# A change to a kernel

A Trainium2 kernel in raw Bass. Each change is traced through the code before it is run; then its result is given, and at the end why.

## The inputs

From the reference program:

~~~python
D_MODEL = 1024
BATCH = 1
SEQ = 256
DEPTH = 2
CHUNK = 64
Q_BLOCK = 128
EPS = 1e-6
N_MOD = 6
MLA_HEADS = 8
MLA_NOPE = 64
MLA_ROPE = 32
MLA_V = 64
Q_LORA = 256
KV_LORA = 128
ROPE_BASE = 10000.0
SB_HEADS = 8
SB_HEAD_DIM = 64
MLA_WIDTH = MLA_HEADS * MLA_V
SB_WIDTH = SB_HEADS * SB_HEAD_DIM
MIX_WIDTH = MLA_WIDTH + SB_WIDTH
IN_COLS = Q_LORA + KV_LORA + MLA_ROPE + 3 * SB_WIDTH
SPLIT_POINTS = (Q_LORA, Q_LORA + KV_LORA, Q_LORA + KV_LORA + MLA_ROPE,
                Q_LORA + KV_LORA + MLA_ROPE + SB_WIDTH,
                Q_LORA + KV_LORA + MLA_ROPE + 2 * SB_WIDTH)
D_FF = 2560
N_EXPERTS = 8
TOP_K = 2
D_FF_EXPERT = 3584
N_DENSE = (DEPTH + 1) // 2
N_MOE = DEPTH // 2
kernel_name = 'hymba_mla_stickbreaking_moe_adaln_chunk_causal'
_drawn_inputs = setup_inputs
def setup_inputs(seed: int = 0) -> dict:
    key = jax.random.key(seed)
    ks = jax.random.split(key, 24)
    f32 = jnp.float32
    def nrm(k, shape, scale):
        return jax.random.normal(k, shape, f32) * scale
    def gain(k, shape):
        return 1.0 + 0.1 * jax.random.normal(k, shape, f32)
    offset = jax.random.randint(ks[2], (BATCH, 1), 0, 64) * CHUNK
    positions = (offset + jnp.arange(SEQ, dtype=jnp.int32)[None, :]).astype(jnp.int32)
    return {
        'x': nrm(ks[0], (BATCH, SEQ, D_MODEL), 1.0),
        'c': nrm(ks[1], (BATCH, D_MODEL), 1.0),
        'positions': positions,
        'w_ada': nrm(ks[3], (DEPTH, D_MODEL, N_MOD * D_MODEL), 0.5 * D_MODEL ** -0.5),
        'b_ada': nrm(ks[4], (DEPTH, N_MOD * D_MODEL), 0.02),
        'g_mix': gain(ks[5], (DEPTH, D_MODEL)),
        'g_ffn': gain(ks[6], (DEPTH, D_MODEL)),
        'w_in': nrm(ks[7], (DEPTH, D_MODEL, IN_COLS), D_MODEL ** -0.5),
        'g_q_lat': gain(ks[8], (DEPTH, Q_LORA)),
        'w_uq': nrm(ks[9], (DEPTH, Q_LORA, MLA_HEADS * (MLA_NOPE + MLA_ROPE)), Q_LORA ** -0.5),
        'g_kv_lat': gain(ks[10], (DEPTH, KV_LORA)),
        'w_ukv': nrm(ks[11], (DEPTH, KV_LORA, MLA_HEADS * (MLA_NOPE + MLA_V)), KV_LORA ** -0.5),
        'g_grp_mla': gain(ks[12], (DEPTH, MLA_WIDTH)),
        'g_grp_sb': gain(ks[13], (DEPTH, SB_WIDTH)),
        'w_out': nrm(ks[14], (DEPTH, MIX_WIDTH, D_MODEL), MIX_WIDTH ** -0.5),
        'w_ff_gate': nrm(ks[15], (N_DENSE, D_MODEL, D_FF), D_MODEL ** -0.5),
        'w_ff_up': nrm(ks[16], (N_DENSE, D_MODEL, D_FF), D_MODEL ** -0.5),
        'w_ff_down': nrm(ks[17], (N_DENSE, D_FF, D_MODEL), D_FF ** -0.5),
        'w_router': nrm(ks[18], (N_MOE, D_MODEL, N_EXPERTS), D_MODEL ** -0.5),
        'b_router': nrm(ks[19], (N_MOE, N_EXPERTS), 0.01),
        'w_ex_gate': nrm(ks[20], (N_MOE, N_EXPERTS, D_MODEL, D_FF_EXPERT), D_MODEL ** -0.5),
        'w_ex_up': nrm(ks[21], (N_MOE, N_EXPERTS, D_MODEL, D_FF_EXPERT), D_MODEL ** -0.5),
        'w_ex_down': nrm(ks[22], (N_MOE, N_EXPERTS, D_FF_EXPERT, D_MODEL), D_FF_EXPERT ** -0.5),
        'g_final': gain(ks[23], (D_MODEL,)),
    }
def setup_inputs(seed=0):
    import zlib
    import numpy as np
    out = dict(_drawn_inputs(seed))
    spreads = {}
    factors = {'g_q_lat': 3.918, 'b_router': 7.861}
    for name, (base, spread) in spreads.items():
        noise = np.random.default_rng([zlib.crc32(name.encode()), seed]).standard_normal(out[name].shape)
        drawn = base * np.exp(spread * noise) if base else spread * noise
        out[name] = __import__('jax').numpy.asarray(drawn.astype(out[name].dtype))
    for name, factor in factors.items():
        out[name] = (out[name] * factor).astype(out[name].dtype)
    return out
~~~

## The kernel

This version passes the check below. Parts that the changes do not touch are left out, as marked.

~~~python
# ... lines 1 to 3 stand in the diff
import concourse.bass as bass
from concourse import mybir
ALU = mybir.AluOpType
ACT = mybir.ActivationFunctionType
AX = mybir.AxisListType
F32 = mybir.dt.float32
F32R = mybir.dt.float32r
I32 = mybir.dt.int32
U32 = mybir.dt.uint32
P = 128
EPS = 1e-6
CHUNK = 64
MASKED = -1e30
ROPE_BASE = 10000.0
# ... lines 18 to 23 stand in the diff
ROUND = 12582912.0
PI_IN = 3.1415925
def trunk_kernel(nc, x_in, c_in, positions, w_ada, b_ada, g_mix, g_ffn, w_in, g_q_lat, w_uq, g_kv_lat,
                 w_ukv, g_grp_mla, g_grp_sb, w_out, w_ff_gate, w_ff_up, w_ff_down, w_router, b_router,
                 w_ex_gate, w_ex_up, w_ex_down, g_final, out):
    L, D, _ = w_ada.shape
    T = x_in.shape[1]
    G = T // P
    KD = D // P
# ... lines 33 to 40 left out
    FF = w_ff_gate.shape[2]
    E, FE = w_ex_gate.shape[1], w_ex_gate.shape[3]
    FC, EC = FF // 512, FE // 512
# ... lines 44 to 53 left out
        for half in range(2):
# ... lines 55 to 72 left out
    order = ffn_order(EC)
    ff_order = ffn_order(FC)
    chunks = [(0, c) for c in range(12)] + [(1, c) for c in (0, 1, 2, 3, 6, 7, 8, 9, 4, 5, 10, 11)]
    IN_FF = range(10, 20)
# ... lines 77 to 82 left out
    for l in range(L):
# ... lines 84 to 92 left out
        for half in range(2):
# ... lines 94 to 114 left out
        if l == 0:
            n_ff = len(stream)
            done = 2 * IN_FF.start
# ... lines 118 to 124 left out
    N0 = len(stream)
# ... lines 126 to 130 left out
    units_of = {use: [n for n, s in enumerate(stream) if s[3] == use] for use in counts}
    S0 = counts["split"]
    NU = len(order)
    at = {u: j for j, u in enumerate(order)}
# ... lines 135 to 140 stand in the diff
        def sem(name):
            return ctx.enter_context(nc.semaphore(name))
        bank = [ctx.enter_context(nc.psum_tensor(f"bank{i}", [P, 512], F32)) for i in range(8)]
        raw = sb("raw", [P, RAW, UNIT])
        w_hi = sb("w_hi", [P, SPLIT, UNIT], F32R)
        w_lo = sb("w_lo", [P, SPLIT, UNIT], F32R)
# ... lines 147 to 155 left out
        h_lo = sb("h_lo", [P, KD, T], F32R)
        ident = sb("ident", [P, P])
        ones = sb("ones", [P, P])
        from_here = sb("from_here", [P, P])
# ... lines 160 to 165 stand in the diff
        mod = sb("mod", [P, L, 2, 2, KD])
        modt = sb("modt", [P, 2, KD])
        squares = sb("squares", [P, 4])
# ... lines 169 to 171 left out
        ring_sum = sb("ring_sum", [P, 2, 512])
# ... lines 173 to 206 left out
        norm_only.close()
        ff_sum = sb("ff_sum", [P, len(IN_FF), 512], where=ffn)
        ffn.close()
        moe = ExitStack()
# ... lines 211 to 219 stand in the diff
        acc = sb("acc", [P, G, D], where=moe)
        sel = sb("sel", [P, G, P], where=moe)
        sel_t = sb("sel_t", [P, T], F32R, where=moe)
        logits = sb("logits", [P, G, E], where=moe)
        logits_t = e_act[0:E, 0:T]
        top = sb("top", [P, G, 8], where=moe)
        topi = sb("topi", [P, G, 8], U32, where=moe)
        topf = sb("topf", [P, G, 8], where=moe)
        hot = sb("hot", [P, G, 2, E], where=moe)
# ... lines 229 to 235 stand in the diff
        full_i = sb("full_i", [P, 1], I32, where=moe)
        moe.close()
        pre = ExitStack()
        rows1 = sb("rows1", [P, P], where=pre)
# ... lines 240 to 248 left out
        unit_in = [sem(f"unit_in{i}") for i in range(RAW)]
        small_in = sem("small_in"); pos_in = sem("pos_in"); x_in_s = sem("x_in_s")
        bias_in = sem("bias_in"); router_in = sem("router_in"); final_in = sem("final_in")
        hi_done = sem("hi_done"); lo_done = sem("lo_done")
        split_used = sem("split_used"); plain_used = sem("plain_used")
# ... lines 254 to 260 left out
        cs_ready = sem("cs_ready"); w_done = sem("w_done"); stick_done = sem("stick_done"); pv_done = sem("pv_done")
        osb_done = sem("osb_done")
        latn_done = sem("latn_done"); lat_tp = sem("lat_tp"); latt_done = sem("latt_done")
        kv_act = sem("kv_act"); qtok_done = sem("qtok_done"); vmla_done = sem("vmla_done"); qkrot_done = sem("qkrot_done")
        qk_tp = sem("qk_tp"); qt_act = sem("qt_act"); qt_dve = sem("qt_dve")
        s_ready = sem("s_ready"); max_done = sem("max_done"); p_done = sem("p_done"); p_tp = sem("p_tp")
        pt_done = sem("pt_done"); mpv_done = sem("mpv_done"); omla_done = sem("omla_done")
        quarter_done = sem("quarter_done"); x_done = sem("x_done")
# ... lines 269 to 275 stand in the diff
        e_tp = sem("e_tp"); ehi_done = sem("ehi_done"); elo_done = sem("elo_done")
        ye_done = sem("ye_done"); yl_done = sem("yl_done"); sc_ready = sem("sc_ready"); acc_done = sem("acc_done")
        acc_zero = sem("acc_zero"); ye_end = sem("ye_end"); yl_end = sem("yl_end"); sc_end = sem("sc_end")
        acc_end = sem("acc_end"); fin_acc = sem("fin_acc"); fin_x = sem("fin_x"); fin_y = sem("fin_y")
        out_done = sem("out_done")
        act_own = sem("act_own"); dve_own = sem("dve_own"); pool_own = sem("pool_own")
        ONE_LAYER = 3
        block = ctx.enter_context(nc.Block())
        def unit_view(n):
            _, k, cols, _ = stream[n]
# ... lines 286 to 289 left out
        def _(sp):
# ... lines 291 to 311 left out
            for n in range(2, N0):
                if n == 10:
                    for part, t in ((2, gate_m), (5, gate_f)):
                        sp.dma_start(t[:, :], bias(0, part)).then_inc(bias_in, 16)
                if n == n_ff + 8:
                    sp.wait_ge(x_done, 4)
                    sp.dma_start(gate_m[:, :], bias(1, 2)).then_inc(bias_in, 16)
                if n == n_second + RAW + 1:
# ... lines 320 to 329 stand in the diff
                        dst = raw[:, slot, :].rearrange("p (k n) -> p k n", k=2)
                    else:
                        w = w_ex_gate if kind == "gate" else w_ex_up
                        src = w[0, bass.ds(e, 1), half * 512:(half + 1) * 512, c * 512:(c + 1) * 512].rearrange(
                            "o (k p) n -> p (o k) n", p=P)
                        dst = raw[:, slot, :].rearrange("p (k n) -> p k n", k=4)
                    sp.dma_start(dst, src).then_inc(unit_in[slot], 16)
            sp.dma_start(final_gain[:, :], g_final.rearrange("(o d) -> o d", o=1).to_broadcast([P, D])).then_inc(final_in, 16)
            sp.dma_start(wr[:, :, :], w_router[0].rearrange("(k p) e -> p k e", p=P)).then_inc(router_in, 16)
            sp.dma_start(br[:, :], b_router[0:1, :].to_broadcast([P, E])).then_inc(router_in, 16)
# ... lines 340 to 352 stand in the diff
            sp.wait_ge(out_done, 16 * G)
        @block.gpsimd
        def _(pool):
            n = 0
            for t in (ident, from_here, before, chunked, strict, ones, slot_no):
                if t is slot_no:
                    pool.iota(t[:, :], pattern=[[1, P]], base=0, channel_multiplier=0,
                              allow_small_or_imprecise_dtypes=True).then_inc(pool_own, 1)
# ... lines 361 to 367 left out
            pool.wait_ge(pool_own, n)
            pool.affine_select(out=ident[:, :], in_=ident[:, :], compare_op=ALU.not_equal, fill=1.0, base=0,
                               pattern=[[-1, P]], channel_multiplier=1).then_inc(consts, 1)
            pool.affine_select(out=from_here[:, :], in_=from_here[:, :], compare_op=ALU.is_ge, fill=0.0, base=0,
                               pattern=[[-1, P]], channel_multiplier=1).then_inc(consts, 1)
            pool.affine_select(out=before[:, :], in_=before[:, :], compare_op=ALU.is_gt, fill=0.0, base=0,
                               pattern=[[1, P]], channel_multiplier=-1).then_inc(consts, 1)
# ... lines 375 to 380 stand in the diff
        def _(act_e):
            own = [0]
            def link(ins):
                ins.then_inc(act_own, 1)
                own[0] += 1
                act_e.wait_ge(act_own, own[0])
            def hi(s):
                n = units_of["split"][s]
                words = stream[n][1] * stream[n][2]
# ... lines 390 to 409 left out
            for l in range(L):
# ... lines 411 to 531 left out
                if l == 0:
                    for j, (kind, c, half) in enumerate(ff_order):
                        if j >= FF_FIRST:
                            hi(s); s += 1
                        if (kind, half) == ("up", 1):
                            act_e.wait_ge(split_used, ends["gate", c])
                            if c > 0:
                                act_e.wait_ge(a_done, 2 * c)
                            for i in range(2):
                                act_e.activation(act[:, 2 * i:2 * i + 2, :], bank[i][:, :].rearrange("p (k t) -> p k t", t=T),
                                                 ACT.Silu).then_inc(silu_done, 1)
            act_e.wait_ge(rd_done, 1)
            act_e.activation(tw[:, :, 1], tw[:, :, 0], ACT.Exp).then_inc(re_done, 1)
# ... lines 545 to 594 stand in the diff
            act_e.preload_act_table_set(EXP_LN)
            for g in range(G):
                act_e.wait_ge(fin_x, 2 * g + 2)
# ... lines 598 to 600 left out
        def _(dve):
            own = [0]
            def link(ins):
                ins.then_inc(dve_own, 1)
                own[0] += 1
                dve.wait_ge(dve_own, own[0])
            def lo(s):
                n = units_of["split"][s]
                words = stream[n][1] * stream[n][2]
# ... lines 610 to 920 left out
            for g in range(G):
                ins = dve.max_index(topi[:, g, :], top[:, g, :], logits[:, g, :])
# ... lines 923 to 927 left out
            for g in range(G):
                for i in range(2):
                    ins = dve.tensor_scalar(hot[:, g, i, :], slot_no[:, 0:E], topf[:, g, i:i + 1], None, ALU.is_equal)
# ... lines 931 to 933 left out
            dve.tensor_tensor(chosen[:, :, :], hot[:, :, 0, :], hot[:, :, 1, :], ALU.add).then_inc(ch_done, 1)
# ... lines 935 to 937 left out
            link(dve.tensor_tensor(tw[:, :, 3], tw[:, :, 1], tw[:, :, 2], ALU.mult))
            for g in range(G):
                link(dve.tensor_scalar(comb[:, g, :], hot[:, g, 0, :], tw[:, g, 2:3], None, ALU.mult))
                link(dve.scalar_tensor_tensor(out=comb[:, g, :], in0=hot[:, g, 1, :], scalar=tw[:, g, 3:4],
# ... lines 942 to 955 stand in the diff
            def add_rows(i, done):
                g, half = i // 2, i % 2
# ... lines 958 to 1031 stand in the diff
            gb = gate_f[:, :].rearrange("p (o d) -> p o d", o=1).to_broadcast([P, G, D])
            dve.tensor_tensor(acc[:, :, :], acc[:, :, :], gb, ALU.mult).then_inc(fin_acc, 1)
            dve.wait_ge(fin_acc, 1)
            dve.tensor_tensor(x[:, :, :], x[:, :, :], acc[:, :, :], ALU.add).then_inc(fin_acc, 1)
# ... lines 1036 to 1039 left out
            for i in range(4):
                g, half = i // 2, i % 2
                cs = slice(half * 512, (half + 1) * 512)
# ... lines 1043 to 1054 left out
        def _(pe):
# ... lines 1056 to 1137 left out
            for l in range(L):
# ... lines 1139 to 1288 left out
                if l == 0:
                    for c in range(FC + 1):
# ... lines 1291 to 1297 left out
                        if c > 0:
                            pe.wait_ge(a_done, 2 * c)
                            cc = c - 1
                            for pair in range(2):
# ... lines 1302 to 1306 left out
                                for half in range(2):
                                    for g in range(G):
                                        for k in range(2):
                                            kk = 2 * pair + k
                                            cs = slice(half * 512, (half + 1) * 512)
# ... lines 1312 to 1328 left out
            o = lambda i: bank[5][:, i * E:(i + 1) * E]
            mm(o(0), before[:, :], chosen[:, 0, :], start=True, stop=True, skip_group_check=True)
            mm(o(1), before[:, :], chosen[:, 1, :], start=False, stop=False, skip_group_check=True)
# ... lines 1332 to 1346 stand in the diff
            def scatter(i, done):
                g, half = i // 2, i % 2
                for part in (ye_hi, ye_lo):
# ... lines 1350 to 1384 stand in the diff
                            cs = slice(half * 512, (half + 1) * 512)
                            last = product(bank[4 + half][:, :], e_hi[:, c % 2, kk, :], e_lo[:, c % 2, kk, :],
                                           wh[:, k, cs], wl[:, k, cs], c == 0 and kk == 0, c == EC - 1 and kk == 3)
# ... lines 1388 to 1406 stand in the diff
                        if c == EC - 1:
# ... lines 1408 to 1424 stand in the diff
            for i in range(4):
                if i >= 2:
                    pe.wait_ge(acc_end, i - 1)
# ... lines 1428 to 1431 left out
def kernel(**inputs):
# ... lines 1433 to 1440 left out
    shape = inputs["x"].shape
# ... lines 1442 to 1445 left out
~~~

## The check

Each version is built for the chip and then run in the instruction-level simulator with its race detector on. The run must end, and the outputs must be finite and agree with the reference within bounds. A version can fail by a data race, a semaphore race, a deadlock, NaN or inf, wrong values, a read of memory that it has not written, or a refusal by the build. The simulator fills memory that was never written with NaN and refuses most reads of bytes that still belong to an earlier tile.

## Change 1, to the kernel above

~~~diff
--- before.py
+++ after.py
@@ -1,3 +1,4 @@
+import math
 from contextlib import ExitStack
 from itertools import islice
 import numpy as np
@@ -18,6 +19,7 @@
 EXP_LN = "natural_log_exp_and_others"
 ABSENT = 4096.0
 RAW = 7
+HALF = 64
 SPLIT = 3
 UNIT = 2048
 TURN = (6.28125, float(np.float32(0.0019350051879882812)), float(2 * np.pi - 6.28125 - 0.0019350051879882812))
@@ -135,6 +137,8 @@
     def sb_heads(i):
         return [i, i + 2, i + 4, i + 6] if i < 2 else [4 * ((i - 2) // 2) + (i - 2) % 2 + a for a in (0, 2)]
     assert NU % RAW == 0 and NU % SPLIT == 0
+    SMALL = E // 2
+    COLS = 6
     with ExitStack() as ctx:
         def sb(name, shape, dt=F32, where=None):
             return (where or ctx).enter_context(nc.sbuf_tensor(name, shape, dt))
@@ -160,6 +164,7 @@
         before = sb("before", [P, P])
         strict = sb("strict", [P, T])
         chunked = sb("chunked", [P, T])
+        fold = sb("fold", [P, HALF])
         slot_no = sb("slot_no", [P, P])
         cols1 = sb("cols1", [P, P])
         cols2 = sb("cols2", [P, 32])
@@ -211,9 +216,15 @@
         hfm = sb("hfm", [P, KD, T], where=moe)
         e_act = sb("e_act", [P, 512], where=moe)
         e_hi = sb("e_hi", [P, 2, 4, P], F32R, where=moe)
+        in_small = ExitStack()
+        u_pre = sb("u_pre", [P, 512], where=in_small)
+        in_small.close()
         e_lo = sb("e_lo", [P, 2, 4, P], F32R, where=moe)
         hgf = sb("hgf", [P, KD, P], where=moe)
         hg_hi = sb("hg_hi", [P, KD, P], F32R, where=moe)
+        in_small = ExitStack()
+        f_act = sb("f_act", [P, 4, HALF], where=in_small)
+        in_small.close()
         hg_lo = sb("hg_lo", [P, KD, P], F32R, where=moe)
         ye_hi = sb("ye_hi", [P, D], F32R, where=moe)
         ye_lo = sb("ye_lo", [P, D], F32R, where=moe)
@@ -229,7 +240,8 @@
         tw = sb("tw", [P, G, 4], where=moe)
         chosen = sb("chosen", [P, G, E], where=moe)
         comb = sb("comb", [P, G, E], where=moe)
-        place = sb("place", [P, 2 * E + 1, 4], where=moe)
+        place = sb("place", [P, 2 * E + 1, COLS], where=moe)
+        order_i = sb("order_i", [P, E], I32, where=moe)
         now = sb("now", [P, 4], where=moe)
         w_before = sb("w_before", [P, G], where=moe)
         full = sb("full", [P, 1], where=moe)
@@ -269,7 +281,9 @@
         silu_done = sem("silu_done"); a_done = sem("a_done")
         lgt_ready = sem("lgt_ready"); lgt_done = sem("lgt_done"); lg_ready = sem("lg_ready")
         rd_done = sem("rd_done"); re_done = sem("re_done"); ch_done = sem("ch_done"); pos_ready = sem("pos_ready")
-        place_done = sem("place_done")
+        place_done = sem("place_done"); order_ready = sem("order_ready"); fold_ready = sem("fold_ready")
+        gate_kept = sem("gate_kept"); up_kept = sem("up_kept"); folded = sem("folded"); fsilu = sem("fsilu")
+        fact_done = sem("fact_done"); fhi_done = sem("fhi_done"); flo_done = sem("flo_done")
         sel_done = sem("sel_done"); hg_ready = sem("hg_ready"); hgf_done = sem("hgf_done"); hg_done = sem("hg_done")
         sw_tp = sem("sw_tp"); sw_done = sem("sw_done")
         esilu = sem("esilu"); ea_done = sem("ea_done")
@@ -320,10 +334,10 @@
                     sp.wait_ge(x_done, 8)
                     sp.dma_start(gate_f[:, :], bias(1, 5)).then_inc(bias_in, 16)
                 load(n)
-            def load_expert(q, e):
+            def load_expert(done, e):
                 for j, (kind, c, half) in enumerate(order):
                     slot = (N0 + j) % RAW
-                    sp.wait_ge(lo_done, q * NU + (S0 + j - RAW + 1))
+                    sp.wait_ge(lo_done, done + (S0 + j - RAW + 1))
                     if kind == "down":
                         r0 = c * 512 + half * 256
                         src = w_ex_down[0, bass.ds(e, 1), r0:r0 + 256, :].rearrange("o (k p) n -> p (o k) n", p=P)
@@ -340,13 +354,15 @@
             sp.wait_ge(plain_used, counts["pe"])
             sp.wait_ge(vec_used, counts["dve"])
             sp.wait_ge(lo_done, S0)
-            with sp.Fori(0, E) as q:
-                load_expert(q, q)
+            load_expert(0, 0)
+            sp.wait_ge(order_ready, 1)
+            with sp.Fori(1, E) as q:
+                load_expert(q * NU, sp.value_load(order_i[0:1, bass.ds(q, 1)], min_val=1, max_val=E - 1))
             sp.wait_ge(place_done, 1)
             more = sp.value_load(full_i[0:1, 0:1])
             with sp.If(more > P):
-                with sp.Fori(0, E) as e:
-                    load_expert(e + E, e)
+                with sp.Fori(0, E) as q:
+                    load_expert((q + E) * NU, sp.value_load(order_i[0:1, bass.ds(q, 1)], min_val=0, max_val=E - 1))
             for g in range(G):
                 sp.wait_ge(fin_y, g + 1)
                 sp.dma_start(out[0, g * P:(g + 1) * P, :], y[:, g, :]).then_inc(out_done, 16)
@@ -375,6 +391,11 @@
             pool.affine_select(out=strict[:, 0:P], in_=strict[:, 0:P], compare_op=ALU.is_gt, fill=MASKED, base=0,
                                pattern=[[1, P]], channel_multiplier=-1).then_inc(consts, 1)
             pool.memset(chunked[0:CHUNK, P + CHUNK:2 * P], MASKED).then_inc(consts, 1)
+            pool.memset(fold[:, :], 0.0).then_inc(pool_own, 1)
+            for i in range(2):
+                pool.wait_ge(pool_own, n + 1 + i)
+                pool.affine_select(out=fold[:, :], in_=fold[:, :], compare_op=ALU.not_equal, fill=1.0, base=-HALF * i,
+                                   pattern=[[-1, HALF]], channel_multiplier=1).then_inc(pool_own if i == 0 else fold_ready, 1)
             pool.wait_ge(x_done, 8 * L - 4)
             pool.memset(acc[:, :, :], 0.0).then_inc(acc_zero, 1)
         @block.scalar
@@ -545,50 +566,77 @@
             def evacuate_rows(done):
                 for i in range(2):
                     act_e.activation(ye_hi[:, i * 512:(i + 1) * 512], bank[4 + i][:, :], ACT.Copy).then_inc(done, 1)
-            def evacuate_gathered(q, half):
-                act_e.wait_ge(hg_ready, q * 2 + (half + 1))
+            def evacuate_gathered(N, half, cols):
+                act_e.wait_ge(hg_ready, N(2, half + 1))
                 for k in range(4 * half, 4 * half + 4):
-                    act_e.activation(hgf[:, k, :], bank[6 + k // 4][:, (k % 4) * P:(k % 4 + 1) * P], ACT.Identity,
+                    act_e.activation(hgf[:, k, 0:cols], bank[6 + k // 4][:, (k % 4) * P:(k % 4) * P + cols], ACT.Identity,
                                      bias=mod[:, 1, 1, 0, k:k + 1], scale=mod[:, 1, 1, 1, k:k + 1]).then_inc(hgf_done, 1)
-            def evacuate_selection(q):
-                act_e.wait_ge(sw_tp, q + 1)
+            def evacuate_selection(N):
+                act_e.wait_ge(sw_tp, N(1, 1))
                 act_e.activation(sel_t[:, :], bank[3][:, 0:T], ACT.Copy).then_inc(sw_done, 1)
-            def expert(q):
-                def hi_e(j):
-                    act_e.wait_ge(unit_in[(N0 + j) % RAW], q * (16 * NU // RAW) + 16 * ((N0 + j) // RAW + 1))
-                    act_e.wait_ge(split_used, q * NU + (S0 + j - SPLIT + 1))
-                    act_e.activation(w_hi[:, (S0 + j) % SPLIT, :], raw[:, (N0 + j) % RAW, :], ACT.Copy).then_inc(hi_done, 1)
+            def hi_of(N, j):
+                act_e.wait_ge(unit_in[(N0 + j) % RAW], N(16 * NU // RAW, 16 * ((N0 + j) // RAW + 1)))
+                act_e.wait_ge(split_used, N(NU, S0 + j - SPLIT + 1))
+                act_e.activation(w_hi[:, (S0 + j) % SPLIT, :], raw[:, (N0 + j) % RAW, :], ACT.Copy).then_inc(hi_done, 1)
+            def between_experts(N, j, cols):
+                if order[j] == ("gate", 0, 1):
+                    act_e.wait_ge(split_used, N(NU, S0))
+                    evacuate_rows(ye_done)
+                if order[j] == ("gate", 0, 0):
+                    evacuate_gathered(N, 0, cols)
+                    evacuate_gathered(N, 1, cols)
+                if order[j] == ("gate", 1, 0):
+                    evacuate_selection(N)
+            def large(N, M):
                 def silu(c):
-                    act_e.wait_ge(split_used, q * NU + (S0 + at["gate", c, 1] + 1))
+                    act_e.wait_ge(split_used, N(NU, S0 + at["gate", c, 1] + 1))
                     act_e.activation(e_act[:, :], bank[0][:, :], ACT.Silu).then_inc(esilu, 1)
                 def high_t(c):
-                    act_e.wait_ge(e_tp, q * EC + (c + 1))
+                    act_e.wait_ge(e_tp, M(EC, c + 1))
                     act_e.activation(e_hi[:, c % 2, :, :], bank[2][:, :].rearrange("p (k t) -> p k t", t=P),
                                      ACT.Copy).then_inc(ehi_done, 1)
                 for j, (kind, c, half) in enumerate(order):
-                    hi_e(j)
-                    if (kind, c, half) == ("gate", 0, 1):
-                        act_e.wait_ge(split_used, q * NU + S0)
-                        evacuate_rows(ye_done)
+                    hi_of(N, j)
+                    between_experts(N, j, P)
                     if (kind, half) == ("up", 1):
                         if c > 0:
                             high_t(c - 1)
                         silu(c)
-                    if (kind, c, half) == ("gate", 0, 0):
-                        evacuate_gathered(q, 0)
-                        evacuate_gathered(q, 1)
-                    if (kind, c, half) == ("gate", 1, 0):
-                        evacuate_selection(q)
                     if (kind, c, half) == ("down", EC - 1, 0):
                         high_t(EC - 1)
+            def small(N, M):
+                def keep_gate(c):
+                    act_e.wait_ge(split_used, N(NU, S0 + at["gate", c, 1] + 1))
+                    act_e.activation(e_act[:, :], bank[0][:, :], ACT.Copy).then_inc(gate_kept, 1)
+                def keep_up(c):
+                    act_e.wait_ge(split_used, N(NU, S0 + at["up", c, 1] + 1))
+                    act_e.activation(u_pre[:, :], bank[1][:, :], ACT.Copy).then_inc(up_kept, 1)
+                def silu_t(c):
+                    act_e.wait_ge(folded, M(EC, c + 1))
+                    act_e.activation(f_act[:, :, :], bank[2][:, 0:4 * HALF].rearrange("p (k t) -> p k t", t=HALF),
+                                     ACT.Silu).then_inc(fsilu, 1)
+                for j, (kind, c, half) in enumerate(order):
+                    hi_of(N, j)
+                    between_experts(N, j, HALF)
+                    if (kind, half) == ("up", 1):
+                        if c > 0:
+                            silu_t(c - 1)
+                        keep_gate(c)
+                    if (kind, c, half) == ("gate", 1, 1):
+                        keep_up(0)
+                    if (kind, half) == ("down", 1) and c + 1 < EC:
+                        keep_up(c + 1)
+                    if (kind, c, half) == ("down", EC - 1, 0):
+                        silu_t(EC - 1)
             act_e.preload_act_table(ACT.Silu)
-            with act_e.Fori(0, E) as q:
-                expert(q)
+            with act_e.Fori(0, SMALL) as p:
+                large(lambda per, n: p * (2 * per) + n, lambda per, n: p * per + n)
+                small(lambda per, n: p * (2 * per) + (per + n), lambda per, n: p * per + n)
             act_e.wait_ge(place_done, 1)
             more = act_e.value_load(full_i[0:1, 0:1])
             with act_e.If(more > P):
                 with act_e.Fori(E, 2 * E) as q:
-                    expert(q)
+                    large(lambda per, n: q * per + n, lambda per, n: q * per + (n - SMALL * per))
                 act_e.wait_ge(split_used, S0 + 2 * E * NU)
             act_e.wait_ge(split_used, S0 + E * NU)
             evacuate_rows(ye_end)
@@ -942,14 +990,34 @@
                                               in1=comb[:, g, :], op0=ALU.mult, op1=ALU.add))
             dve.wait_ge(pos_ready, 1)
             by_expert = lambda t: t.rearrange("p g e -> p e g")
-            slots = place[:, 0:E, 0:G]
+            words = [0]
+            def scratch(*shape):
+                n = math.prod(shape)
+                v = ring_sum[:, :, :].rearrange("p a n -> p (a n)")[:, words[0]:words[0] + n]
+                words[0] += n
+                names = "abc"[:len(shape)]
+                return v.rearrange(f"p ({' '.join(names)}) -> p {' '.join(names)}", **dict(zip(names, shape)))
+            table = scratch(E, COLS)
+            key = scratch(E)
+            under = scratch(E - 1, E - 1)
+            rank = scratch(E - 1)
+            spot = scratch(E - 1)
+            pick = scratch(E - 1, E - 1)
+            parts = scratch(E - 1, COLS, E - 1)
+            slots = table[:, :, 0:G]
             link(dve.scalar_tensor_tensor(out=slots, in0=by_expert(chosen[:, :, :]), scalar=-ABSENT,
                                           in1=bank[5][:, 0:G * E].rearrange("p (g e) -> p e g", g=G),
                                           op0=ALU.mult, op1=ALU.add))
             link(dve.tensor_scalar(slots, slots, ABSENT, None, ALU.add))
-            def select(slot):
-                for g in range(G):
-                    dve.tensor_scalar(sel[:, g, :], slot_no[:, :], slot[:, g:g + 1], None, ALU.is_equal).then_inc(sel_done, 1)
+            def select(slot, small):
+                for g in range(G):
+                    if small:
+                        dve.tensor_scalar(sel[:, g, :].rearrange("p (a c) -> p a c", a=2),
+                                          slot_no[:, 0:HALF].rearrange("p (o c) -> p o c", o=1).to_broadcast([P, 2, HALF]),
+                                          slot[:, g:g + 1], None, ALU.is_equal).then_inc(sel_done, 1)
+                    else:
+                        dve.tensor_scalar(sel[:, g, :], slot_no[:, :], slot[:, g:g + 1], None,
+                                          ALU.is_equal).then_inc(sel_done, 1)
             def low_rows(i, done):
                 c = slice(i * 512, (i + 1) * 512)
                 dve.tensor_tensor(ye_lo[:, c], bank[4 + i][:, :], ye_hi[:, c].bitcast(F32), ALU.subtract).then_inc(done, 1)
@@ -958,74 +1026,121 @@
                 a = acc[:, g, half * 512:(half + 1) * 512]
                 dve.scalar_tensor_tensor(out=a, in0=bank[6 + i % 2][:, :], scalar=w_before[:, g:g + 1], in1=a,
                                          op0=ALU.mult, op1=ALU.add).then_inc(done, 1)
-            def split_gathered(q):
+            def split_gathered(N, small):
                 for i in range(2):
-                    dve.wait_ge(hgf_done, q * KD + (4 * i + 4))
+                    dve.wait_ge(hgf_done, N(KD, 4 * i + 4))
                     part = slice(4 * i, 4 * i + 4)
-                    dve.tensor_copy(hg_hi[:, part, :], hgf[:, part, :]).then_inc(hg_done, 1)
-                    dve.wait_ge(hg_done, q * 4 + (2 * i + 1))
-                    dve.tensor_tensor(hg_lo[:, part, :], hgf[:, part, :], hg_hi[:, part, :].bitcast(F32),
-                                      ALU.subtract).then_inc(hg_done, 1)
-            link(dve.tensor_reduce(full[:, :], bank[5][:, 2 * E:3 * E], AX.X, ALU.max))
-            select(place[:, 0, :])
-            link(dve.tensor_scalar(place[:, E:2 * E, 0:G], slots, float(-P), None, ALU.add))
-            for r in range(2):
-                link(dve.tensor_copy(place[:, r * E:(r + 1) * E, 2:2 + G], by_expert(comb[:, :, :])))
+                    if small:
+                        h, l, src = hg_hi[:, part, 0:HALF], hg_hi[:, part, HALF:P], hgf[:, part, 0:HALF]
+                    else:
+                        h, l, src = hg_hi[:, part, :], hg_lo[:, part, :], hgf[:, part, :]
+                    dve.tensor_copy(h, src).then_inc(hg_done, 1)
+                    dve.wait_ge(hg_done, N(4, 2 * i + 1))
+                    dve.tensor_tensor(l, src, h.bitcast(F32), ALU.subtract).then_inc(hg_done, 1)
+            link(dve.tensor_copy(table[:, :, 5], bank[5][:, 2 * E:3 * E]))
+            select(table[:, 0, :], False)
+            link(dve.tensor_copy(table[:, :, 2:4], by_expert(comb[:, :, :])))
+            link(dve.tensor_copy(table[:, :, 4], slot_no[:, 0:E]))
+            link(dve.scalar_tensor_tensor(out=key, in0=table[:, :, 5], scalar=float(E), in1=slot_no[:, 0:E], op0=ALU.mult,
+                                          op1=ALU.add))
+            n7 = E - 1
+            across_row = lambda v: v.rearrange("p (o f) -> p o f", o=1).to_broadcast([P, n7, n7])
+            across_col = lambda v: v.rearrange("p (e o) -> p e o", o=1).to_broadcast([P, n7, n7])
+            link(dve.tensor_tensor(under, across_row(key[:, 1:E]), across_col(key[:, 1:E]), ALU.is_lt))
+            link(dve.tensor_reduce(rank, under, AX.X, ALU.add))
+            link(dve.tensor_scalar(spot, rank, SMALL - 0.5, 1.0 - E, ALU.is_ge, ALU.mult))
+            link(dve.scalar_tensor_tensor(out=spot, in0=rank, scalar=2.0, in1=spot, op0=ALU.mult, op1=ALU.add))
+            link(dve.tensor_tensor(pick, across_row(spot), across_col(slot_no[:, 0:n7]), ALU.is_equal))
+            for j in range(COLS):
+                ins = dve.tensor_tensor(parts[:, :, j, :], pick, across_row(table[:, 1:E, j]), ALU.mult)
+                own[0] += 1
+                ins.then_inc(dve_own, 1)
+            dve.wait_ge(dve_own, own[0])
+            link(dve.tensor_reduce(place[:, 1:E, :], parts, AX.X, ALU.add))
+            link(dve.tensor_copy(place[:, 0, :], table[:, 0, :]))
+            dve.tensor_copy(order_i[:, :], place[:, 0:E, 4]).then_inc(order_ready, 1)
+            link(dve.tensor_copy(place[:, E:2 * E, :], place[:, 0:E, :]))
+            for i, cap in enumerate((P, HALF)):
+                link(dve.tensor_scalar(place[:, E + i:2 * E:2, 0:G], place[:, i:E:2, 0:G], float(-cap), None, ALU.add))
             link(dve.memset(place[:, 2 * E, :], ABSENT))
-            link(dve.tensor_copy(now[:, :], place[:, 0, :]))
+            link(dve.tensor_copy(now[:, :], place[:, 0, 0:4]))
+            link(dve.tensor_tensor(full[:, :], place[:, 0, 5:6], place[:, E - 2, 5:6], ALU.max))
+            link(dve.scalar_tensor_tensor(out=full[:, :], in0=place[:, E - 1, 5:6], scalar=float(P // HALF), in1=full[:, :],
+                                          op0=ALU.mult, op1=ALU.max))
             dve.tensor_scalar(sel_t[:, :], strict[:, :], 0.0, None, ALU.mult).then_inc(sw_done, 1)
             link(dve.memset(w_before[:, :], 0.0))
             dve.tensor_copy(full_i[:, :], full[:, :]).then_inc(place_done, 1)
             base = own[0]
             dve.wait_ge(acc_zero, 1)
-            def expert(q):
-                def lo_e(j):
-                    dve.wait_ge(hi_done, q * NU + (S0 + j + 1))
-                    sl = (S0 + j) % SPLIT
-                    dve.tensor_tensor(w_lo[:, sl, :], raw[:, (N0 + j) % RAW, :], w_hi[:, sl, :].bitcast(F32),
-                                      ALU.subtract).then_inc(lo_done, 1)
+            def lo_of(N, j):
+                dve.wait_ge(hi_done, N(NU, S0 + j + 1))
+                sl = (S0 + j) % SPLIT
+                dve.tensor_tensor(w_lo[:, sl, :], raw[:, (N0 + j) % RAW, :], w_hi[:, sl, :].bitcast(F32),
+                                  ALU.subtract).then_inc(lo_done, 1)
+            def between_experts(N, j, small, following, next_small):
+                if order[j] == ("gate", 0, 0):
+                    split_gathered(N, small)
+                if order[j] == ("gate", 0, 1):
+                    for i in range(2):
+                        dve.wait_ge(ye_done, N(2, i + 1))
+                        low_rows(i, yl_done)
+                if order[j] == ("up", 0, 0):
+                    for i in range(4):
+                        dve.wait_ge(sc_ready, N(4, i + 1))
+                        add_rows(i, acc_done)
+                if order[j] == ("down", 3, 1):
+                    dve.wait_ge(acc_done, N(4, 4))
+                    dve.tensor_copy(w_before[:, :], now[:, 2:4]).then_inc(dve_own, 1)
+                    dve.wait_ge(dve_own, N(2, base + 1))
+                    dve.tensor_copy(now[:, :], place[:, bass.ds(following, 1), 0:4]).then_inc(dve_own, 1)
+                    dve.wait_ge(dve_own, N(2, base + 2))
+                    select(now, next_small)
+            def large(N, M, following, next_small):
                 def gated(c):
-                    dve.wait_ge(esilu, q * EC + (c + 1))
-                    dve.wait_ge(split_used, q * NU + (S0 + at["up", c, 1] + 1))
+                    dve.wait_ge(esilu, M(EC, c + 1))
+                    dve.wait_ge(split_used, N(NU, S0 + at["up", c, 1] + 1))
                     dve.tensor_tensor(e_act[:, :], e_act[:, :], bank[1][:, :], ALU.mult).then_inc(ea_done, 1)
                 def low_t(c):
-                    dve.wait_ge(ehi_done, q * EC + (c + 1))
+                    dve.wait_ge(ehi_done, M(EC, c + 1))
                     dve.tensor_tensor(e_lo[:, c % 2, :, :], bank[2][:, :].rearrange("p (k t) -> p k t", t=P),
                                       e_hi[:, c % 2, :, :].bitcast(F32), ALU.subtract).then_inc(elo_done, 1)
                 for j, (kind, c, half) in enumerate(order):
-                    lo_e(j)
-                    if (kind, c, half) == ("gate", 0, 0):
-                        split_gathered(q)
-                    if (kind, c, half) == ("gate", 0, 1):
-                        for i in range(2):
-                            dve.wait_ge(ye_done, q * 2 + (i + 1))
-                            low_rows(i, yl_done)
-                    if (kind, c, half) == ("up", 0, 0):
-                        for i in range(4):
-                            dve.wait_ge(sc_ready, q * 4 + (i + 1))
-                            add_rows(i, acc_done)
+                    lo_of(N, j)
+                    between_experts(N, j, False, following, next_small)
                     if (kind, half) == ("up", 1) and c > 0:
                         low_t(c - 1)
                     if (kind, c, half) == ("gate", 1, 1):
                         gated(0)
-                    if (kind, c, half) == ("down", 3, 1):
-                        dve.wait_ge(acc_done, q * 4 + 4)
-                        dve.tensor_copy(w_before[:, :], now[:, 2:4]).then_inc(dve_own, 1)
-                        dve.wait_ge(dve_own, q * 2 + (base + 1))
-                        dve.tensor_copy(now[:, :], place[:, bass.ds(q + 1, 1), :]).then_inc(dve_own, 1)
-                        dve.wait_ge(dve_own, q * 2 + (base + 2))
-                        select(now)
                     if (kind, half) == ("down", 1) and c + 1 < EC:
                         gated(c + 1)
                     if (kind, c, half) == ("down", EC - 1, 0):
                         low_t(EC - 1)
-            with dve.Fori(0, E) as q:
-                expert(q)
+            def small(N, M, following):
+                def gated_t(c):
+                    dve.wait_ge(fsilu, M(EC, c + 1))
+                    dve.tensor_tensor(f_act[:, :, :], f_act[:, :, :],
+                                      bank[2][:, 4 * HALF:8 * HALF].rearrange("p (k t) -> p k t", t=HALF),
+                                      ALU.mult).then_inc(fact_done, 1)
+                    dve.wait_ge(fact_done, M(EC, c + 1))
+                    h, l = e_hi[:, c % 2, :, 0:HALF], e_hi[:, c % 2, :, HALF:P]
+                    dve.tensor_copy(h, f_act[:, :, :]).then_inc(fhi_done, 1)
+                    dve.wait_ge(fhi_done, M(EC, c + 1))
+                    dve.tensor_tensor(l, f_act[:, :, :], h.bitcast(F32), ALU.subtract).then_inc(flo_done, 1)
+                for j, (kind, c, half) in enumerate(order):
+                    lo_of(N, j)
+                    between_experts(N, j, True, following, False)
+                    if (kind, half) == ("up", 1) and c > 0:
+                        gated_t(c - 1)
+                    if (kind, c, half) == ("down", EC - 1, 0):
+                        gated_t(EC - 1)
+            with dve.Fori(0, SMALL) as p:
+                large(lambda per, n: p * (2 * per) + n, lambda per, n: p * per + n, p * 2 + 1, True)
+                small(lambda per, n: p * (2 * per) + (per + n), lambda per, n: p * per + n, p * 2 + 2)
             dve.wait_ge(place_done, 1)
             more = dve.value_load(full_i[0:1, 0:1])
             with dve.If(more > P):
                 with dve.Fori(E, 2 * E) as q:
-                    expert(q)
+                    large(lambda per, n: q * per + n, lambda per, n: q * per + (n - SMALL * per), q + 1, False)
                 dve.wait_ge(acc_done, 8 * E)
             dve.wait_ge(acc_done, 4 * E)
             dve.wait_ge(gate_done, 8)
@@ -1332,15 +1447,16 @@
             mm(o(1), ones[:, :], chosen[:, 0, :], start=False, stop=True, skip_group_check=True)
             mm(o(2), ones[:, :], chosen[:, 0, :], start=False, stop=False, skip_group_check=True)
             mm(o(2), ones[:, :], chosen[:, 1, :], start=False, stop=True, skip_group_check=True).then_inc(pos_ready, 1)
-            def gather(q):
-                pe.wait_ge(sel_done, q * 2 + 2)
+            def gather(N, small):
+                cols = HALF if small else P
+                pe.wait_ge(sel_done, N(2, 2))
                 for k in range(KD):
                     for g in range(G):
-                        last = mm(bank[6 + k // 4][:, (k % 4) * P:(k % 4 + 1) * P], y[:, g, k * P:(k + 1) * P], sel[:, g, :],
-                                  start=(k % 4 == 0 and g == 0), stop=g == 1, skip_group_check=True)
+                        last = mm(bank[6 + k // 4][:, (k % 4) * P:(k % 4) * P + cols], y[:, g, k * P:(k + 1) * P],
+                                  sel[:, g, 0:cols], start=(k % 4 == 0 and g == 0), stop=g == 1, skip_group_check=True)
                     if k % 4 == 3:
                         last.then_inc(hg_ready, 1)
-            def selection_t(q):
+            def selection_t():
                 for g in range(G):
                     last = pe.transpose(bank[3][:, g * P:(g + 1) * P], sel[:, g, :], ident[:, :])
                 last.then_inc(sw_tp, 1)
@@ -1350,35 +1466,47 @@
                     last = mm(bank[6 + i % 2][:, :], sel_t[:, g * P:(g + 1) * P], part[:, half * 512:(half + 1) * 512],
                               start=part is ye_hi, stop=part is ye_lo, skip_group_check=True)
                 last.then_inc(done, 1)
-            gather(0)
-            def expert(q):
-                def unit(kind, c, half):
-                    j = at[(kind, c, half)]
-                    pe.wait_ge(lo_done, q * NU + (S0 + j + 1))
-                    sl = (S0 + j) % SPLIT
-                    k = 2 if kind == "down" else 4
-                    f = lambda w: w[:, sl, :].rearrange("p (k n) -> p k n", k=k)
-                    return f(w_hi), f(w_lo)
+            gather(lambda per, n: n, False)
+            pe.wait_ge(fold_ready, 1)
+            def unit(N, kind, c, half):
+                j = at[(kind, c, half)]
+                pe.wait_ge(lo_done, N(NU, S0 + j + 1))
+                sl = (S0 + j) % SPLIT
+                k = 2 if kind == "down" else 4
+                f = lambda w: w[:, sl, :].rearrange("p (k n) -> p k n", k=k)
+                return f(w_hi), f(w_lo)
+            def add_last_expert(N):
+                pe.wait_ge(yl_done, N(2, 2))
+                pe.wait_ge(sw_done, N(1, 1))
+                for i in range(4):
+                    if i >= 2:
+                        pe.wait_ge(acc_done, N(4, i - 1))
+                    scatter(i, sc_ready)
+                selection_t()
+            def gather_next(N, small):
+                pe.wait_ge(acc_done, N(4, 4))
+                gather(lambda per, n: N(per, per + n), small)
+            def large(N, M, next_small):
                 def into(kind, c, b):
                     for half in range(2):
-                        wh, wl = unit(kind, c, half)
+                        wh, wl = unit(N, kind, c, half)
                         if (kind, c) == ("gate", 0):
-                            pe.wait_ge(hg_done, q * 4 + (2 * half + 2))
+                            pe.wait_ge(hg_done, N(4, 2 * half + 2))
                         for k in range(4):
                             kk = 4 * half + k
                             last = product(bank[b][:, :], hg_hi[:, kk, :], hg_lo[:, kk, :], wh[:, k, :], wl[:, k, :],
                                            kk == 0, kk == 7)
                         last.then_inc(split_used, 1)
                 def act_t(c):
-                    pe.wait_ge(ea_done, q * EC + (c + 1))
+                    pe.wait_ge(ea_done, M(EC, c + 1))
                     if c > 0:
-                        pe.wait_ge(elo_done, q * EC + c)
+                        pe.wait_ge(elo_done, M(EC, c))
                     for a in range(4):
                         last = pe.transpose(bank[2][:, a * P:(a + 1) * P], e_act[:, a * P:(a + 1) * P], ident[:, :])
                     last.then_inc(e_tp, 1)
                 def down(c, pair):
-                    pe.wait_ge(elo_done, q * EC + (c + 1))
-                    wh, wl = unit("down", c, pair)
+                    pe.wait_ge(elo_done, M(EC, c + 1))
+                    wh, wl = unit(N, "down", c, pair)
                     for half in range(2):
                         for k in range(2):
                             kk = 2 * pair + k
@@ -1388,19 +1516,13 @@
                     last.then_inc(split_used, 1)
                 for c in range(EC):
                     if c > 0:
-                        pe.wait_ge(esilu, q * EC + c)
+                        pe.wait_ge(esilu, M(EC, c))
                     into("gate", c, 0)
                     if c == 0:
-                        pe.wait_ge(yl_done, q * 2 + 2)
-                        pe.wait_ge(sw_done, q + 1)
-                        for i in range(4):
-                            if i >= 2:
-                                pe.wait_ge(acc_done, q * 4 + (i - 1))
-                            scatter(i, sc_ready)
-                        selection_t(q)
+                        add_last_expert(N)
                     else:
                         act_t(c - 1)
-                        pe.wait_ge(ea_done, q * EC + c)
+                        pe.wait_ge(ea_done, M(EC, c))
                     into("up", c, 1)
                     if c > 0:
                         down(c - 1, 0)
@@ -1408,17 +1530,70 @@
                             act_t(EC - 1)
                         down(c - 1, 1)
                     if c == EC - 2:
-                        pe.wait_ge(acc_done, q * 4 + 4)
-                        gather(q + 1)
+                        gather_next(N, next_small)
                 down(EC - 1, 0)
                 down(EC - 1, 1)
-            with pe.Fori(0, E) as q:
-                expert(q)
+            def small(N, M):
+                def into(kind, c, b):
+                    for half in range(2):
+                        wh, wl = unit(N, kind, c, half)
+                        if (kind, c) == ("gate", 0):
+                            pe.wait_ge(hg_done, N(4, 2 * half + 2))
+                        for k in range(4):
+                            kk = 4 * half + k
+                            mm(bank[b][:, :], hg_hi[:, kk, :], wh[:, k, :], start=kk == 0, stop=False, skip_group_check=True)
+                            last = mm(bank[b][:, :], hg_hi[:, kk, :], wl[:, k, :], start=False, stop=kk == 7,
+                                      skip_group_check=True)
+                        last.then_inc(split_used, 1)
+                def fold_t(c):
+                    pe.wait_ge(gate_kept, M(EC, c + 1))
+                    pe.wait_ge(up_kept, M(EC, c + 1))
+                    if c > 0:
+                        pe.wait_ge(flo_done, M(EC, c))
+                    for i, pre in enumerate((e_act, u_pre)):
+                        for a in range(4):
+                            o = (4 * i + a) * HALF
+                            last = mm(bank[2][:, o:o + HALF], pre[:, a * P:(a + 1) * P], fold[:, :], start=(i, a) == (0, 0),
+                                      stop=True, skip_group_check=True)
+                    last.then_inc(folded, 1)
+                def down(c, pair):
+                    pe.wait_ge(flo_done, M(EC, c + 1))
+                    wh, wl = unit(N, "down", c, pair)
+                    for half in range(2):
+                        for k in range(2):
+                            kk = 2 * pair + k
+                            cs = slice(half * 512, (half + 1) * 512)
+                            mm(bank[4 + half][:, :], e_hi[:, c % 2, kk, :], wh[:, k, cs], start=c == 0 and kk == 0,
+                               stop=False, skip_group_check=True)
+                            last = mm(bank[4 + half][:, :], e_hi[:, c % 2, kk, :], wl[:, k, cs], start=False,
+                                      stop=c == EC - 1 and kk == 3, skip_group_check=True)
+                    last.then_inc(split_used, 1)
+                for c in range(EC):
+                    if c > 0:
+                        pe.wait_ge(gate_kept, M(EC, c))
+                    into("gate", c, 0)
+                    if c == 0:
+                        add_last_expert(N)
+                    else:
+                        fold_t(c - 1)
+                    into("up", c, 1)
+                    if c > 0:
+                        down(c - 1, 0)
+                        if c == EC - 1:
+                            fold_t(EC - 1)
+                        down(c - 1, 1)
+                    if c == EC - 2:
+                        gather_next(N, False)
+                down(EC - 1, 0)
+                down(EC - 1, 1)
+            with pe.Fori(0, SMALL) as p:
+                large(lambda per, n: p * (2 * per) + n, lambda per, n: p * per + n, True)
+                small(lambda per, n: p * (2 * per) + (per + n), lambda per, n: p * per + n)
             pe.wait_ge(place_done, 1)
             more = pe.value_load(full_i[0:1, 0:1])
             with pe.If(more > P):
                 with pe.Fori(E, 2 * E) as q:
-                    expert(q)
+                    large(lambda per, n: q * per + n, lambda per, n: q * per + (n - SMALL * per), False)
                 pe.wait_ge(sw_done, 2 * E + 1)
             pe.wait_ge(sw_done, E + 1)
             pe.wait_ge(yl_end, 2)
~~~

### Trace

**1. Hunks, in order.**
- Constants: `HALF`=64, `SMALL`=4, `COLS`=6.
- Buffers: `fold` [128,64]; `u_pre` laid under `e_lo`, `f_act` under `hg_lo`; `place` six columns wide; `order_i`.
- Nine semaphores.
- SP: expert 0 is loaded statically, the others through `order_i`.
- Pool: builds `fold`.
- ACT, DVE, PE: the loop body becomes `large` then `small`, with counters as lambdas N (all experts) and M (one kind).
- DVE: a sort in `ring_sum` scratch fills `place`; `select`, `split_gathered` and `gather` gain a small form.

**2. Is the fold matrix right and ordered?** The memset takes `pool_own` to n+1. The first select waits n+1 and gives n+2; the second waits n+2 and increments `fold_ready`. The predicates are p-c and p-c-64, so ones stand at c=p and c=p-64. PE waits `fold_ready` before its loop. The count n rests partly on left-out lines, but `pool.wait_ge(pool_own, n)` uses it as the running total. Ordered.

**3. Scratch and sort.** Words are 48+8+49+7+7+49+294=462, inside 1024. Earlier `ring_sum` users are left out. The key is count*8+e, all distinct. `under[e,f]` is key[f]<key[e], so rank ascends with count. `spot` = 2*rank-7*(rank>=3.5) sends ranks 0..6 to 0,2,4,6,1,3,5. At place 1+spot, ranks 0..3 land at 1,3,5,7 (small) and ranks 4..6 at 2,4,6 (large); expert 0 stays at 0. The six `parts` writes are followed by a wait on the full count, then the reduce [128,7,6,7] to [128,7,6]. Column 4 holds the id, so `order_i[1..7]` lies in 1..7, matching the SP bounds. All 17 rows of `place` are written: 0, 1..7, 8..15 and 16.

**4. Can a token be lost when a small expert exceeds 64?** `full` is max(count at 0, count at 6, 2*count at 7). Place 6 has the largest large count and place 7 the largest small one, so `more > P` fires exactly when either cap is exceeded. Rows 8..15 subtract 128 at even places and 64 at odd ones. Rank 3 has three larger counts above it; four counts total at most 512, so it is at most 128, and 64+128 covers it. A large one is at most 256. No token is dropped.

**5. Does bank 5 collide?** DVE reads counts with `table[:, :, 5]` under `link`, before `select`. In the lines shown, ACT touches bank 5 only in `evacuate_rows`, after `evacuate_gathered` waited `hg_ready`, which comes from PE's gather, which waited `sel_done`. The skill's PSUM page makes even read/read a collision; this chain separates the two.

**6. Small arithmetic.** `hg_hi` holds high parts in columns 0:64 and low parts in 64:128, both written before `hg_done` N(4,2) and N(4,4). Each gate matmul gives 128 rows; `fold` adds rows r and r+64 while transposing. All eight outputs in bank 2 are disjoint columns; only the first has start, which clears the bits, so the others overwrite, as the skill's PSUM page describes. Down again gives 128 rows, high and low. The small `sel` repeats its 64 columns, so `sel_t` adds both halves in the scatter. The sum is complete.

**7. Do PE, ACT and DVE stall one another inside `small`?** PE's shown order is gate0, up0, gate1, fold0, up1, down0, gate2, and so on.
- First: `keep_gate(0)` follows `hi_of` of up 0,1; `keep_up(0)` follows `hi_of` of gate 1,1, which needs only the first three units. `fold_t(0)` therefore gets both counts at 1. `silu_t(0)` runs at up 1,1, then `gated_t(0)`, then down 0.
- Middle, c=3: `keep_up(3)` sits at down 2,1 and needs up 3,1, which PE issues before down 2. `fold_t(3)` comes after gate 4.
- Last, c=6: `keep_up(6)` stands at down 5,1, whose `hi_of` needs up 6,0 finished; PE's `fold_t(6)` stands after down 5,0 and is released. `silu_t(6)` at down 6,0 needs `folded` 7 and split units through up 6,1. PE has passed both, so no cycle closes.

The body of `ffn_order` is left out; these positions agree with the printed PE sequence.

**8. Counts across loops.** N for p=0 large is n, small is per+n, p=3 small is 7*per+n. M is p*per+n for each kind. In overflow q=8, M gives 8*per-4*per+n, following four large rounds. `gather_next` turns (2,2) into N(2,4), the next expert's selection. `unit_in` rises 16*42/7=96 per expert, and SP's `q * NU` agrees. `dve_own` advances 2 per expert from `base`. Each new semaphore has one incrementing engine.

**9. Is `u_pre` over `e_lo` raced?** ACT's first `u_pre` write waits `split_used` of the small expert's up 0,1. PE is past the large expert's down 6, the last `e_lo` read, and had waited `elo_done`. The other way, DVE's `low_t(0)` waits `ehi_done`, hence `e_tp`, hence PE beyond `fold_t(6)`; the skill states that matmuls complete in program order. Both directions close.

**10. And `f_act` over `hg_lo`?** ACT's `silu_t(0)` waits `folded`, after PE's last `hg_lo` read. Later ACT writes are held by PE's `flo_done` wait in `fold_t`. On return, `split_gathered` writes `hg_lo` after DVE's own last `f_act` read; the skill gives VectorE a strict FIFO, and DVE waits `hg_done` of an intervening copy. No unordered pair.

**11. Other reuse.** Bank 2: ACT reads the first half, DVE the second after `fsilu`; PE returns after `flo_done`. Bank 0: `gate_kept`; bank 1: `up_kept` in `fold_t`. `e_act`: `keep_gate(c)` follows `silu_t(c-1)`, so fold's read is over. `e_hi[c%2]`: `fsilu` descends from `fold_t(c)`, after down c-2. RAW within `gated_t` is guarded by `fact_done` and `fhi_done`.

**12. Legality.** `gated_t` has one PSUM input; `fold` and its partners are fp32 matmuls; F32R low parts go through DVE writes into `e_hi` or `hg_hi`. The added permanent bytes are 256+136+32 per partition; the total cannot be formed. `value_load` at a loop-indexed column is new; the Trainium skill does not say how it is built.

**13. Weighing.** No race, wrong count or lost term was found. The riskiest new access is the alternating overlay of `f_act` and `hg_lo`, closed by `act_e.wait_ge(folded, M(EC, c + 1))` and DVE order. Remaining doubt lies in the indexed `value_load` and unseen space. The forecast is a pass.

Verdict before the run: it passes the check (chance of passing: 77 in 100).

### Result

The version passed the check. It also gave the right result on a Trainium2 chip.

## Why change 1 passed

A near version failed with a data race:

~~~text
PsumBankConflict: PSUM bank conflict (core 0): Activation READ(bank5) and the earlier DVE READ(bank5) both use PSUM bank 5, partitions 0-31, and nothing orders them: the earlier instruction is DVE instruction #567 and engine Activation is only synchronized with DVE instructions through #563.
[cut]
~~~

From that version to this one:

~~~diff
--- before.py
+++ after.py
@@ -1006,5 +1006,4 @@
             parts = scratch(E - 1, COLS, E - 1)
             slots = table[:, :, 0:G]
-            counted = bank[5][:, 2 * E:3 * E]
             link(dve.scalar_tensor_tensor(out=slots, in0=by_expert(chosen[:, :, :]), scalar=-ABSENT,
                                           in1=bank[5][:, 0:G * E].rearrange("p (g e) -> p e g", g=G),
@@ -1039,9 +1038,9 @@
                     dve.wait_ge(hg_done, N(4, 2 * i + 1))
                     dve.tensor_tensor(l, src, h.bitcast(F32), ALU.subtract).then_inc(hg_done, 1)
+            link(dve.tensor_copy(table[:, :, 5], bank[5][:, 2 * E:3 * E]))
             select(table[:, 0, :], False)
             link(dve.tensor_copy(table[:, :, 2:4], by_expert(comb[:, :, :])))
             link(dve.tensor_copy(table[:, :, 4], slot_no[:, 0:E]))
-            link(dve.tensor_copy(table[:, :, 5], counted))
-            link(dve.scalar_tensor_tensor(out=key, in0=counted, scalar=float(E), in1=slot_no[:, 0:E], op0=ALU.mult,
+            link(dve.scalar_tensor_tensor(out=key, in0=table[:, :, 5], scalar=float(E), in1=slot_no[:, 0:E], op0=ALU.mult,
                                           op1=ALU.add))
             n7 = E - 1
~~~

The place where the near version broke is bank 5. It holds the expert counts for the DVE sort, and ACT reads it for expert 0 in `evacuate_rows(ye_done)`. ACT's `split_used` wait there asks only for `S0` on the first trip. What orders ACT behind DVE is `select`, `sel_done`, PE's `gather`, `hg_ready`, then `evacuate_gathered`, which stands one unit earlier.

That chain covers only DVE work issued before `select`. The passing line `link(dve.tensor_copy(table[:, :, 5], bank[5][:, 2 * E:3 * E]))` stands just before `select(table[:, 0, :], False)` and waits for its own completion; `key` then reads SBUF.

The near version read `counted`, a view of bank 5, twice after `select`: once for column 5 and once for `key`. Its message says Activation was synchronized with DVE only through #563, while the DVE read of bank 5 was #567; The diff moves no other read of bank 5 and the repair passes, so #567 is one of those two reads. The PSUM page decides it: two engines in one bank and quadrant must be ordered, reads against reads included. The kernel before the change was protected because its bank 5 `tensor_reduce` into `full` was linked before `select`.

The trace in hindsight. The forecast was right. Step 5 decided it: it named the linked copy before `select` and followed `sel_done` and `hg_ready` to ACT, the pair of the near version. Step 12 says "added permanent bytes are 256+136+32": only `fold`'s 256 are permanent, since the 136 added to `place` and the 32 of `order_i` are `where=moe`. Step 1 also lists `gather` under DVE, but it is PE code. The other recounted numbers hold: 462 scratch words, 96 per expert, nine semaphores.

Step 2 rests on the left-out total n, step 3 on unseen `ring_sum` users, step 5's "only" on unseen earlier ACT lines, and step 7 on the left-out `ffn_order`. The pass settles that the indexed `value_load` builds and that space suffices; the chip run also gave the right result.

To carry over. When a change adds a read of a PSUM bank that another engine reads later, find the increment that releases that engine and check that the read completes before it; read against read counts.
